# A change to a kernel

A Trainium2 kernel in Tile. Each change is traced through the code before it is run; then its result is given, and at the end why.

## The inputs

From the reference program:

~~~python
D_MODEL = 1024
BATCH = 1
SEQ = 256
DEPTH = 2
HEAD_DIM = 64
NSA_Q_HEADS = 6
NSA_KV_HEADS = 2
NSA_HPG = NSA_Q_HEADS // NSA_KV_HEADS
NSA_WIDTH = NSA_Q_HEADS * HEAD_DIM
N_BRANCH = 3
NSA_KV_COLS = N_BRANCH * 2 * NSA_KV_HEADS * HEAD_DIM
CMP_BLOCK = 32
CMP_STRIDE = 16
CMP_HIDDEN = 64
SEL_BLOCK = 64
SEL_TOP_N = 16
WINDOW = 512
FORCE_SCORE = 1.0e4
GLA_HEADS = 6
GLA_DK = 32
GLA_DV = 64
GLA_WIDTH = GLA_HEADS * GLA_DV
GLA_GATE_RANK = 16
GLA_GATE_NORM = 16.0
GLA_CHUNK = 64
POOL_WINDOWS = (2, 4, 8, 16)
POOL_GROUPS = 4
POOL_GROUP = 64
POOL_WIDTH = POOL_GROUPS * POOL_GROUP
MIX_WIDTH = NSA_WIDTH + GLA_WIDTH + POOL_WIDTH
SPLIT_SIZES = (NSA_WIDTH, NSA_KV_COLS, NSA_Q_HEADS * N_BRANCH,
               GLA_HEADS * GLA_DK, GLA_HEADS * GLA_DK, GLA_WIDTH, GLA_GATE_RANK, GLA_WIDTH,
               POOL_WIDTH)
P_IN = sum(SPLIT_SIZES)
D_FF = 4 * D_MODEL
ROPE_THETA = 500000.0
ROPE_DIM = HEAD_DIM // 4
Q_BLOCK = 128
SEL_Q_BLOCK = 32
LN_EPS = 1e-5
CONV_A = 4
def setup_inputs(seed=0):
    out = dict(first_inputs(seed))
    for name, value in second_inputs(seed + 1).items():
        if name != "x":
            out[name + "_2"] = value
    return out
def setup_inputs(seed=0):
    import zlib
    import numpy as np
    out = dict(_drawn_inputs(seed))
    spreads = {}
    factors = {'gla_b_gate': 8.0,
     'gla_norm_g': 8.0,
     'pool_scale': 8.0,
     'l0_lru_b_a_2': 39.829,
     'l0_lru_b_x_2': 8.0,
     'l0_ffn_conv_b_2': 5.399,
     'l1_ssm_conv_b_2': 7.753,
     'l1_ffn_conv_b_2': 8.0,
     'cmp_pos': 4.088}
    for name, (base, spread) in spreads.items():
        noise = np.random.default_rng([zlib.crc32(name.encode()), seed]).standard_normal(out[name].shape)
        drawn = base * np.exp(spread * noise) if base else spread * noise
        out[name] = __import__('jax').numpy.asarray(drawn.astype(out[name].dtype))
    for name, factor in factors.items():
        out[name] = (out[name] * factor).astype(out[name].dtype)
    return out
~~~

## The kernel

This version passes the check below. Parts that the changes do not touch are left out, as marked.

~~~python
from contextlib import ExitStack
import numpy as np
import concourse.bass as bass
import concourse.tile as tile
from concourse import mybir
F32 = mybir.dt.float32
F32R = mybir.dt.float32r
U32 = mybir.dt.uint32
AF = mybir.ActivationFunctionType
OP = mybir.AluOpType
AX = mybir.AxisListType
PSUM = bass.MemoryType.PSUM
# ... lines 13 to 30 left out
def _cols(v):
    return np.ascontiguousarray(np.asarray(v).reshape(-1, 128).T)
OFF = np.cumsum([0, 384, 768, 18, 192, 192, 384, 16, 384, 256])
def _w_in_groups():
    q0, kv0, gt0, gq0, gk0, gv0, gl0, og0, pu0 = OFF[:9]
    kv = lambda b, j, g: list(kv0 + ((b * 2 + j) * 2 + g) * 64 + np.arange(64))
    g_k = [c for b in range(3) for g in range(2) for c in kv(b, 0, g)]
    g_q = [q0 + (g * 3 + h) * 64 + d for h in range(3) for g in range(2) for d in range(64)]
    g_q += [gt0 + (g * 3 + h) * 3 + b for b in range(3) for h in range(3) for g in range(2)]
    g_q += list(gl0 + np.arange(16))
    g_v = [c for b in (1, 2) for g in range(2) for c in kv(b, 1, g)]
    g_gv = list(gv0 + np.arange(384))
    fm = [c for g in range(2) for c in kv(0, 1, g)]
# ... lines 44 to 49 left out
def prep1(i, add, vec):
    x = np.asarray(i["x"])[0]
    add("xT", _row_chunks(x.T, 8)[0])
    for l in range(L):
# ... lines 54 to 74 left out
        bd = np.zeros((2, 128, 128), np.float32)
        for g in range(4):
            s = (g % 2) * 64
            bd[g // 2, s:s + 64, s:s + 64] = pw[g]
        g2 = np.zeros((128, 192), np.float32)
        g2[:16] = np.asarray(i["gla_w_gate2"])[l]
        add(f"sm{l}", np.concatenate([c2, np.concatenate([pos, pos]), bd[0], bd[1], g2], 1))
        b = np.zeros((128, 3), np.float32)
        b[:64] = np.asarray(i["gla_b_gate"])[l].reshape(3, 64).T
# ... lines 84 to 88 left out
def consts1(add):
# ... lines 90 to 92 left out
    bd = np.zeros((128, 128), np.float32)
    bd[:64, :64] = bd[64:, 64:] = 1.0 / 64
    add("ones64", bd)
# ... lines 96 to 143 left out
        yield from all_(f"fupa{l}")
        yield from all_(f"fupb{l}")
        for m in range(8):
            yield f"fdna{l}", m, 1024
            if m % 2 == 0:
                yield f"fdnb{l}", m // 2, 768
class Kern:
    def __init__(self, ctx, tc, a, vecs, nvec):
        self.ctx, self.tc, self.nc, self.a, self.vecs = ctx, tc, tc.nc, a, vecs
        E = ctx.enter_context
        self.const = E(tc.tile_pool(name="const", bufs=1))
        self.wraw = E(tc.tile_pool(name="wraw", bufs=3))
        self.whl = E(tc.tile_pool(name="whl", bufs=6))
        self.pp = E(tc.tile_pool(name="pp", bufs=1, space=PSUM))
        self.gi = 0
        self.nvec = nvec
        self.epst = {}
        self.order, self.raws = weights(a), []
    def tables(self, name, behind=None):
        with self.tc.issue_after(behind.ins) if behind else ExitStack():
            self.nc.scalar.preload_act_table_set(name)
    def eps(self, v):
        if v not in self.epst:
            t = self.const.tile([128, 1], F32, name=f"c{len(self.epst)}")
            self.nc.vector.memset(t, v)
            self.epst[v] = t
        return self.epst[v]
    def cload(self, name, pool=None, eng=None):
        ap = self.a[name]
        t = (pool or self.const).tile(list(ap.shape), F32, name=name)
        (eng or self.nc.sync).dma_start(t, ap)
        return t
    def v(self, name, k=0, p=128):
        o = self.vecs[name] + k
        return self.vec[0:p, o:o + 1]
    BANKS = {"mm": 2, "a": 2, "b": 1, "c": 1, "d": 2}
    GEMM = ("mm", "mm", "a", "a", "b", "c")
    def bank(self, tag="d"):
        return self.pp.tile([128, 512], F32, tag=tag, bufs=self.BANKS[tag], name=tag)
    def mbank(self):
        return self.bank("mm")
    def gbank(self):
        self.gi += 1
        return self.bank(self.GEMM[self.gi % len(self.GEMM)])
    def wchunk(self, ap, piece=1024):
        key, out = self.ready
        assert key == (ap.tensor.name, ap.offset, piece), (key, ap.tensor.name, ap.offset, piece)
        self.advance()
        return out
    def fetch(self):
        nxt = next(self.order, None)
        if nxt:
            name, i, piece = nxt
            ap = self.a[name][i]
            n = ap.shape[-1]
            raw = self.wraw.tile([128, 2048], F32, tag="raw", name="raw")
            self.dma = self.nc.sync.dma_start(raw[:, :n], ap)
            self.raws.append(((ap.tensor.name, ap.offset, piece), raw, n, piece))
    def advance(self):
        nc = self.nc
        if not self.raws:
            return
        key, raw, n, piece = self.raws.pop(0)
        out = []
        for s in range(0, n, piece):
            h = self.whl.tile([128, 1024], F32R, tag="wh", name="wh")[:, :piece]
            l = self.whl.tile([128, 1024], F32R, tag="wl", name="wl")[:, :piece]
            nc.scalar.activation(h, raw[:, s:s + piece], AF.Copy)
            nc.vector.tensor_tensor(l, raw[:, s:s + piece], h, op=OP.subtract)
            out.append((h, l))
        self.ready = key, out
        self.fetch()
    def warm(self, n, x, behind=None):
        with self.tc.issue_after(behind.ins) if behind else ExitStack():
            d = self.bank()
            for _ in range(n):
                self.nc.tensor.matmul(d[:, 0:128], lhsT=x, rhs=x, start=True, stop=True)
    def mm3(self, out, lh, ll, rh, rl, first, last, **kw):
        mm = self.nc.tensor.matmul
# ... lines 223 to 228 stand in the diff
    def layernorm(self, pool, h, g, b, xh, xl, after=None, nd=7):
        nc = self.nc
        V, A = nc.vector, nc.scalar
        nt = lambda name: pool.tile([128, 272], F32, name=name, tag=name, bufs=1)[:, :256]
        z0 = nt("z0")
        csb = pool.tile([128, 272], F32R, name="c", tag="u", bufs=2)[:, :256]
        acc = pool.tile([128, 512], F32, name="acc2", tag="acc2", bufs=1)
        state = {}
        if xh is not None:
            gb = view(self.vec, self.vecs[g], [[1, 8], [8, 2]])
            assert self.vecs[b] == self.vecs[g] + 8
            self.split(*(x[:, :, 256:258] for x in self.X), gb)
        def first(k, y):
            if k == 0:
                V.scalar_tensor_tensor(z0, h[:, 0], ALPHA, y, op0=OP.mult, op1=OP.add)
                cp = self.bank()
                nc.tensor.matmul(cp[:, :256], lhsT=self.ones, rhs=z0, start=True, stop=True)
                A.activation(csb, cp[:, :256], AF.Copy, scale=1.0 / 128)
                V.tensor_tensor(h[:, 0], z0, csb, op=OP.subtract)
            else:
                V.scalar_tensor_tensor(h[:, k], h[:, k], ALPHA, y, op0=OP.mult, op1=OP.add)
        def shift(o):
            nc.tensor.matmul(o, lhsT=self.minus, rhs=csb, start=False, stop=True)
        def add(k, y):
            V.tensor_tensor(h[:, k], y, h[:, k], op=OP.add)
        def head():
            st = state["st"]
            m, m2, rs = nt("m"), nt("z0"), nt("rs")
            self.mrs = m, rs
            A.activation(m2, st[:, 0:256], AF.Square, scale=1.0 / D)
            V.scalar_tensor_tensor(m2, st[:, 256:512], 1.0 / D, m2, op0=OP.mult, op1=OP.subtract)
            A.activation(m, st[:, 0:256], AF.Copy, scale=1.0 / D)
            A.activation(m2, m2, AF.Ln, bias=self.eps(LN_EPS))
            A.activation(rs, m2, AF.Exp, scale=-0.5)
            for k in range(3):
                V.tensor_tensor(h[:, k], h[:, k], m, op=OP.subtract)
        def stats(k):
            if xh is not None:
                A.activation(xh[:, k], h[:, k], AF.Copy, scale=self.v(g, k))
                V.scalar_tensor_tensor(xl[:, k], h[:, k], self.v(g, k), xh[:, k], op0=OP.mult, op1=OP.subtract)
            sq = pool.tile([128, 272], F32, name="sq", tag="sq", bufs=3)[:, :256]
            A.activation(sq, h[:, k], AF.Square)
            if k == 0:
                state["sq"] = sq
            elif k == 1:
                V.tensor_tensor(acc[:, 0:256], h[:, 0], h[:, 1], op=OP.add)
                V.tensor_tensor(acc[:, 256:512], state["sq"], sq, op=OP.add)
            elif k < nd:
                V.tensor_tensor(acc[:, 0:256], acc[:, 0:256], h[:, k], op=OP.add)
                V.tensor_tensor(acc[:, 256:512], acc[:, 256:512], sq, op=OP.add)
            else:
                mm = nc.tensor.matmul
                if k == nd:
                    state["st"] = self.bank()
                    mm(state["st"], lhsT=self.ones, rhs=acc, start=True, stop=False, skip_group_check=True)
                st = state["st"]
                mm(st[:, 0:256], lhsT=self.ones, rhs=h[:, k], start=False, stop=k == 7, skip_group_check=True)
                last = mm(st[:, 256:512], lhsT=self.ones, rhs=sq, start=False, stop=k == 7, skip_group_check=True)
                if k == 7:
                    if xh is None:
                        self.warm(WARM, self.ones, last)
                    head()
        def finish():
            m, rs = self.mrs
            for k in range(8):
                V.scalar_tensor_tensor(h[:, k], h[:, k], self.v(g, k), rs, op0=OP.mult, op1=OP.mult)
                if xh is not None:
                    A.activation(xh[:, k], h[:, k], AF.Identity, bias=self.v(b, k))
                    V.scalar_tensor_tensor(xl[:, k], h[:, k], self.v(b, k), xh[:, k], op0=OP.add, op1=OP.subtract)
                else:
                    A.activation(h[:, k], h[:, k], AF.Identity, bias=self.v(b, k))
                    after(k)
                if k + 3 < 8:
                    V.tensor_tensor(h[:, k + 3], h[:, k + 3], m, op=OP.subtract)
            if xh is not None:
                for k in range(8):
                    A.activation(h[:, k], h[:, k], AF.Identity, bias=self.v(b, k))
        return first, shift, add, stats, finish
# ... lines 307 to 319 left out
        V, A = self.nc.vector, self.nc.scalar
# ... lines 321 to 327 left out
    def first_block(self, h, after, late):
        with ExitStack() as c:
# ... lines 330 to 351 left out
            self.S = self.c1.tile([64, 3, 3, 128], F32, name="S")
# ... lines 353 to 362 left out
            for l in range(L):
                with ExitStack() as c2:
                    self.p1 = c2.enter_context(tc.tile_pool(name="p1", bufs=1))
                    self.w1 = c2.enter_context(tc.tile_pool(name="w1", bufs=2))
                    finish = self.mix1(l, h, xh, xl, finish)
                with ExitStack() as c2:
                    self.p1 = c2.enter_context(tc.tile_pool(name="p1f", bufs=1))
                    self.w1 = c2.enter_context(tc.tile_pool(name="w1f", bufs=2))
                    finish = self.ffn1(l, h, xh, xl, after, finish)
            finish()
    def mix1(self, l, h, xh, xl, finish):
        nc, a, p1, w1, k1 = self.nc, self.a, self.p1, self.w1, self.k1
        mm = nc.tensor.matmul
        tr = lambda out, in_: nc.tensor.transpose(out, in_, self.ident[:in_.shape[0], :in_.shape[0]])
        V, A = nc.vector, nc.scalar
# ... lines 378 to 384 left out
        rst = p1.tile([64, 768], F32, name="rst", tag="kT")
        icnt = p1.tile([128, 512], F32, name="icnt", tag="vsb")
# ... lines 387 to 390 left out
        def stage(i):
            if l == 0:
                with self.tc.issue_after(self.dma.ins):
# ... lines 394 to 421 left out
        def behind(f, *args):
            with self.tc.issue_after(self.pe.ins):
# ... lines 424 to 444 left out
        def to_T(dst, src):
            for j in range(3):
                b = self.bank()
                for t in range(2):
                    tr(b[:, t * 128:t * 128 + 128], src[:, t, 2 * j:2 * j + 2].rearrange("p a b -> p (a b)"))
# ... lines 450 to 454 left out
        qT = p1.tile([128, 3, 256], F32, name="qT", tag="qT")
# ... lines 456 to 458 left out
        gq = p1.tile([64, 3, 256], F32, name="gq", tag="gq")
        gk = p1.tile([64, 3, 256], F32, name="gk", tag="gk")
        def ev_g(p, ps):
            s, b = self.normed(ps) if l else (ps, None)
            for i, t in enumerate((gq, gk)):
# ... lines 464 to 482 left out
        def gates():
            b = self.bank()
            for t in range(2):
                tr(b[0:16, t * 128:t * 128 + 128], gsb[:, t, 18:34])
# ... lines 487 to 494 left out
        def pool(p):
            u = up[:, p]
            s2, s4, s8 = (w1.tile([128, 512], F32, name="P", tag="P", bufs=3) for _ in range(3))
# ... lines 498 to 517 left out
        def front():
            G.extend(self.gla_front(l, gq, gk, glT, wg2, rst))
            for p in range(2):
                pool(p)
        kT = p1.tile([128, 3, 256], F32, name="kT", tag="kT")
# ... lines 523 to 528 left out
        def blocks():
            to_T(kT, ksb)
            for j, src in enumerate((kT[:, 0], vcT)):
# ... lines 532 to 554 left out
        def compressed():
            cb = self.bank()
            for g in range(2):
                mm(cb[g * 64:g * 64 + 64, 0:15], lhsT=w2[0:64], rhs=hx[0:64, g * 15:g * 15 + 15], start=True, stop=True)
            vb = self.bank()
            for g in range(2):
                mm(vb[0:96, g * 64:g * 64 + 64], lhsT=self.hxz[64:128, g], rhs=w2[64:128], start=True, stop=True)
                A.activation(self.kcb[g * 64:g * 64 + 64, g * 16:g * 16 + 15], cb[g * 64:g * 64 + 64, 0:15], AF.Copy)
            A.activation(vc, vb[0:96, 0:128], AF.Copy)
        vsb = p1.tile([128, 2, 256], F32, name="vsb", tag="vsb")
        gv = p1.tile([128, 2, 384], F32, name="gv", tag="tb")
        gos = p1.tile([128, 3, 256], F32, name="gos", tag="gos")
        tok(3, lambda t, ps: A.activation(gv[:, t], ps[:, :384], AF.Copy), {0: front, 5: lambda: to_T(qT, qsb)})
        tok(0, lambda t, ps: A.activation(ksb[:, t].rearrange("p a b -> p (a b)"), ps[:, :384], AF.Copy),
            {2: pooled, 6: lambda: self.gla_ends(gq, G)})
# ... lines 570 to 587 left out
        nsa = self.nsa(l, qT, kT, vsb, vc, sg, mh, ml)
# ... lines 589 to 592 left out
        tok(2, lambda t, ps: A.activation(vsb[:, t], ps[:, :256], AF.Copy), {0: last_gla, 2: step, 4: step, 6: step})
# ... lines 594 to 602 left out
    def gemm(self, chunks, nk, per, xh, xl, sink, shift=None, N=256, bank=None, between=None):
# ... lines 604 to 612 left out
                        if between and k in (1, 4):
                            between()
                    if m and shift:
                        shift(o)
                    sink(m, o)
                    m += 1
    def ffn1(self, l, h, xh, xl, after, finish):
        nc, a, p1, w1 = self.nc, self.a, self.p1, self.w1
        V, A = nc.vector, nc.scalar
        hh = p1.tile([128, 32, 256], F32R, name="hh", tag="hh")
        hl = p1.tile([128, 32, 256], F32R, name="hl", tag="hl")
        px = self.gemm_x(a[f"wupa{l}"])
        finish()
        def relu2(m, o, **kw):
            r = w1.tile([128, 256], F32, name="r", tag="r")
            v = w1.tile([128, 256], F32, name="v", tag="v")
            A.activation(r, o, AF.Relu, **kw)
            V.tensor_tensor(v, r, r, op=OP.mult)
            self.split(hh[:, m], hl[:, m], v)
        for m in range(4):
            t, b = self.normed(px[m])
            relu2(m, t, scale=-1.0, bias=b)
        self.gemm(a[f"wupb{l}"], 8, 2, xh, xl, lambda m, o: relu2(4 + m, o), bank=self.gbank)
        nxt = (xh, xl) if l < L - 1 else (None, None, after)
        first, shift, add, stats, finish = self.layernorm(self.nrm, h, f"ln2_g{l}", f"ln2_b{l}", *nxt)
        for m in range(8):
            o = self.gbank()[:, :256]
            for half in range(2):
                pcs = self.wchunk(a[f"wdn{l}"][m * 2 + half])
                for j in range(16):
                    k = half * 16 + j
                    wh, wl = pcs[j // 8]
                    s = slice((j % 8) * 128, (j % 8) * 128 + 128)
                    self.mm3(o, wh[:, s], wl[:, s], hh[:, k], hl[:, k], k == 0, k == 31 and not m)
            if m:
                shift(o)
            first(m, o)
            stats(m)
        return finish
    def sigm_from_neg(self, out, nx):
        A = self.nc.scalar
        A.activation(out, nx, AF.Exp)
        A.activation(out, out, AF.Ln, bias=1.0)
        A.activation(out, out, AF.Exp, scale=-1.0)
    def nsa(self, l, qT, kT, vsb, vc, sg, mh, ml):
        nc, p1, w1 = self.nc, self.p1, self.w1
        mm, V, A = nc.tensor.matmul, nc.vector, nc.scalar
        tr = lambda out, in_: nc.tensor.transpose(out, in_, self.ident)
        nm = self.k1["nmask"]
        gp = [slice(g * 64, g * 64 + 64) for g in range(2)]
        qs = [slice(t * 128, t * 128 + 128) for t in range(2)]
        state, o = {}, {}
        def compressed(t):
            P = w1.tile([128, 6, 16], F32, name="pc", tag="pc")
            sc = self.bank("b")
            for h in range(3):
                mm(sc[:, h * 32:h * 32 + 32], lhsT=qT[:, h, qs[t]], rhs=self.kcb, start=True, stop=True)
            V.scalar_tensor_tensor(P, sc[:, 0:96].rearrange("p (s n) -> p s n", n=16), 0.125,
                                   view(nm, 384 + 16 * t, [[0, 6], [1, 16]]), op0=OP.mult, op1=OP.add)
            m = w1.tile([128, 6], F32, name="cm", tag="cm")
            V.tensor_reduce(m, P, axis=AX.X, op=OP.max)
            V.tensor_scalar(m, m, -1.0e25, None, op0=OP.max)
            V.tensor_tensor(P, P, view(m, 0, [[1, 6], [0, 16]]), op=OP.subtract)
            A.activation(P, P, AF.Exp)
            V.tensor_reduce(m, P, axis=AX.X, op=OP.add)
            V.tensor_scalar(m, m, 1e-30, None, op0=OP.max)
            V.reciprocal(m, m)
            V.tensor_tensor(m, m, sg[:, t, 0:6], op=OP.mult)
            V.tensor_tensor(P, P, view(m, 0, [[1, 6], [0, 16]]), op=OP.mult)
            state["c", t] = P
        def compressed_T(t):
            ct = self.bank("b")
            tr(ct[0:96, 0:128], state["c", t].rearrange("p s n -> p (s n)"))
            for h in range(3):
                r = slice(h * 32, h * 32 + 32)
                A.activation(self.cTb[r, h], ct[r, 0:128], AF.Copy)
        def begin(t):
            o[t] = self.bank("c")
            mm(o[t][:, 0:384], lhsT=vc, rhs=self.cTb.rearrange("p h q -> p (h q)"), start=True, stop=False,
# ... lines 692 to 705 stand in the diff
                    V.tensor_tensor_reduce(P[g][:, c], sp[g][:, c], nm[:, 128 * t:128 * t + W], scale=-0.125,
                                           scalar=3.0e38, op0=OP.add, op1=OP.min, accum_out=m[:, b, g:g + 1])
                    A.activation(P[g][:, c], P[g][:, c], AF.Exp, scale=-1.0, bias=m[:, b, g:g + 1],
                                 accum_out=sm[:, b, g:g + 1])
            V.reciprocal(sm, sm)
            V.tensor_tensor(sm, sm, view(sg, t * 18 + 6 + 2 * h, [[6, 2], [1, 2]]), op=OP.mult)
            for g in range(2):
                for b in range(2):
                    c = slice(b * W, b * W + W)
                    V.tensor_scalar(P[g][:, c], P[g][:, c], sm[:, b, g:g + 1], None, op0=OP.mult)
            state[t, h] = P
# ... lines 717 to 739 stand in the diff
        scores(0, 0)
        yield
        scores(0, 1)
        yield
        compressed_T(0)
        compressed(1)
        yield
        heads = [(t, h) for t in range(2) for h in range(3)]
        for i, (t, h) in enumerate(heads):
            transposes(t, h)
            yield
            if h == 0:
                begin(t)
            outputs(t, h)
            if h == 2:
                end(t)
            if i + 2 < 6:
                scores(*heads[i + 2])
            if i == 1:
                compressed_T(1)
            yield
    def gla_front(self, l, gq, gk, glT, wg2, rst):
        nc, p1, w1, k1 = self.nc, self.p1, self.w1, self.k1
        mm, V, A = nc.tensor.matmul, nc.vector, nc.scalar
        x = p1.tile([64, 3, 256], F32, name="gx", tag="ta")
        y = p1.tile([64, 3, 256], F32, name="gy", tag="gy")
        e = p1.tile([64, 3, 256], F32, name="ge", tag="ge")
        kt = p1.tile([128, 2, 192], F32, name="gkt", tag="gkt")
        dc = p1.tile([64, 3, 4], F32, name="dc", tag="dc")
        f = lambda z: z.rearrange("p a t -> p (a t)")
        for p in range(3):
            b = self.bank()[0:64, :256]
            mm(b, lhsT=wg2[:, p * 64:p * 64 + 64], rhs=glT, start=True, stop=True)
            A.activation(x[:, p], b, AF.Identity, bias=self.v(f"bg{l}", p, 64))
        A.activation(y, x, AF.Abs)
        A.activation(y, y, AF.Exp, scale=-1.0)
        A.activation(y, y, AF.Ln, bias=1.0)
        V.scalar_tensor_tensor(x, x, 0.0, y, op0=OP.min, op1=OP.subtract)
        V.tensor_tensor_scan(f(y), rst, f(x), 0.0, op0=OP.mult, op1=OP.add)
        A.activation(e, y, AF.Exp, scale=1.0 / 16)
        V.tensor_copy(dc, view(e, 63, [[256, 3], [64, 4]]))
        V.scalar_tensor_tensor(e, gq, 32.0 ** -0.5, e, op0=OP.mult, op1=OP.mult)
        A.activation(x, y, AF.Exp, scale=-1.0 / 16)
        V.tensor_tensor(x, gk, x, op=OP.mult)
        ke = gq
        V.tensor_tensor(ke.rearrange("p a (c t) -> p (a c) t", t=64), view(y, 63, [[64, 12], [0, 64]]),
                        y.rearrange("p a (c t) -> p (a c) t", t=64), op=OP.subtract)
        A.activation(ke, ke, AF.Exp, scale=1.0 / 16)
        V.tensor_tensor(ke, gk, ke, op=OP.mult)
        return e, x, kt, dc
    def gla_ends(self, ke, G):
        b = self.bank()
        for t in range(2):
            for p in range(3):
                self.nc.tensor.transpose(b[:, t * 192 + p * 64:t * 192 + p * 64 + 64], ke[:, p, t * 128:t * 128 + 128],
                                         self.ident[0:64, 0:64])
        self.nc.scalar.activation(G[2].rearrange("p a t -> p (a t)"), b[:, 0:384], AF.Copy)
    def gla_back(self, l, G, gv, gos):
        nc, p1, w1, k1 = self.nc, self.p1, self.w1, self.k1
        mm, V, A = nc.tensor.matmul, nc.vector, nc.scalar
        qd, ki, kt, dc = G
        S = self.S
        az = self.asb
        def states():
            for n in range(3):
                b = self.bank("b" if n == 2 else "d")
                r = slice((n % 2) * 64, (n % 2) * 64 + 64)
                for p in range(3):
                    mm(b[0:64, p * 128:p * 128 + 128], lhsT=kt[r, n // 2, p * 64:p * 64 + 64],
                       rhs=gv[r, n // 2, p * 128:p * 128 + 128], start=True, stop=True)
                for i in range(2):
                    d = slice(i * 32, i * 32 + 32)
                    o = S[d, n, :, i * 64:i * 64 + 64]
                    ds = b[d, 0:384].rearrange("p (a v) -> p a v", a=3)[:, :, i * 64:i * 64 + 64]
                    if n == 0:
                        V.tensor_copy(o, ds)
                    else:
                        V.tensor_tensor(o, S[d, n - 1, :, i * 64:i * 64 + 64], view(dc[d], n, [[4, 3], [0, 64]]), op=OP.mult)
# ... lines 818 to 828 left out
        def outputs(t):
            q = slice(t * 128, t * 128 + 128)
            o = self.bank()
            for p in range(3):
                c = slice(p * 128, p * 128 + 128)
                for i in range(2):
                    h = 2 * p + i
                    mm(o[i * 64:i * 64 + 64, c], lhsT=gv[:, t, h * 64:h * 64 + 64], rhs=az[:, h], start=p == 0, stop=False,
                       skip_group_check=True)
            for p in range(3):
                for ch in range(2):
                    n = 2 * t + ch
                    if n:
                        mm(o[:, p * 128 + ch * 64:p * 128 + ch * 64 + 64], lhsT=S[:, n - 1, p], rhs=qd[:, p, n * 64:n * 64 + 64],
                           start=False, stop=ch == 1, skip_group_check=True)
# ... lines 844 to 857 left out
        on = lambda f, t: lambda: f(t)
# ... lines 859 to 862 left out
def prep2(i, add, vec):
    g = lambda n: np.asarray(i[n + "_2"])
    add("metaT", _row_chunks(g("meta_tokens").T, 8)[0])
    for l in range(2):
        for n in ("mix_pre_norm", "mix_post_norm", "ffn_pre_norm", "ffn_post_norm"):
            vec(f"{n}{l}", _cols(g(f"l{l}_{n}")))
        cw, cb = g(f"l{l}_ffn_conv_w"), g(f"l{l}_ffn_conv_b")
        for j in range(3):
            vec(f"fcw{j}{l}", _cols(cw[j]))
        vec(f"fcb{l}", _cols(cb))
# ... lines 873 to 879 left out
    q = 2048 + np.array([(kv * 8 + h) * 64 + d for h in range(8) for kv in range(2) for d in range(64)])
# ... lines 881 to 885 left out
    rows = 1024 + np.array([(kv * 8 + h) * 64 + d for h in range(8) for kv in range(2) for d in range(64)])
# ... lines 887 to 899 left out
    vec("sinkm", np.repeat(s.reshape(2, 8).T, 16, 0))
# ... lines 901 to 913 left out
    vec("dsk", np.repeat(g("l1_d_skip").reshape(16, 2).T, 64, 0))
# ... lines 915 to 919 left out
def consts2(add):
# ... lines 921 to 932 left out
    t = np.repeat(sl.reshape(2, 8).T, 16, 0)
# ... lines 934 to 940 left out
class Kern2(Kern):
    def run(self, out):
# ... lines 943 to 962 left out
        after, done = self.prenorm(h, lambda k: v2[:, w + k:w + k + 1], 0)
# ... lines 964 to 967 left out
        for l in range(2):
# ... lines 969 to 971 left out
            with ExitStack() as c2:
                self.p1 = c2.enter_context(tc.tile_pool(name=f"mx{l}", bufs=1))
                self.w1 = c2.enter_context(tc.tile_pool(name=f"mw{l}", bufs=2))
# ... lines 975 to 980 left out
            with ExitStack() as c2:
                self.p1 = c2.enter_context(tc.tile_pool(name=f"ff{l}", bufs=1))
                self.w1 = c2.enter_context(tc.tile_pool(name=f"fw{l}", bufs=2))
# ... lines 984 to 1067 left out
    def ffn2(self, l, h, rs, lo, lo2, feed):
        nc, a, p1, w1 = self.nc, self.a, self.p1, self.w1
        V, A = nc.vector, nc.scalar
# ... lines 1071 to 1102 left out
        for j in range(2, NF):
# ... lines 1104 to 1107 left out
            for wh, wl in self.wchunk(a[f"fupb{l}"][j - 2]):
                o.append(self.gbank()[:, :N])
# ... lines 1110 to 1132 left out
    def gemm8(self, chunks, xh, xl, N, sink, bank=None):
# ... lines 1134 to 1152 left out
    def conv4(self, y, o, pre, t):
        self.nc.scalar.activation(y, o, AF.Identity, scale=self.v(f"{pre}cw3", t), bias=self.v(f"{pre}cb", t))
# ... lines 1155 to 1159 left out
        V, A = nc.vector, nc.scalar
        e, w, ln = (tmp[:, i] for i in range(3))
        A.activation(e, x, AF.Abs)
        A.activation(e, e, AF.Exp, scale=-1.0)
# ... lines 1164 to 1169 left out
    def griffin(self, h, rs, feed):
        nc, a, p1, w1 = self.nc, self.a, self.p1, self.w1
        V, A, mm = nc.vector, nc.scalar, nc.tensor.matmul
# ... lines 1173 to 1179 left out
        tr = p1.tile([128, 8, T2], F32, name="ltr", tag="ltr")
# ... lines 1181 to 1189 left out
        sp = p1.tile([128, 8], F32, name="lsp")
        o = self.vecs["lam"]
        V.tensor_scalar(sp, self.vec[:, o:o + 8], -1.0, None, op0=OP.mult)
        last = self.softplus(sp, p1.tile([128, 4, 8], F32, name="lst"))
        V.tensor_scalar(sp, sp, -4.0, None, op0=OP.mult)
# ... lines 1195 to 1200 left out
        with self.tc.issue_after(self.last.ins), self.tc.issue_after(last.ins):
# ... lines 1202 to 1204 left out
        def lru_gates(k):
            ti = w1.tile([128, T2], F32, name="lti", tag="ll1", bufs=3)
            for j, dst in ((0, tr[:, k]), (1, ti)):
# ... lines 1208 to 1212 left out
            return A.activation(tt[:, k], tr[:, k], AF.Tanh, scale=sp[:, k:k + 1], bias=sp[:, k:k + 1])
        def lru(k):
            l1 = w1.tile([128, T2], F32, name="ll1", tag="ll1", bufs=3)
            A.activation(l1, tt[:, k], AF.Ln, scale=-1.0, bias=1.0)
            A.activation(tt[:, k], tt[:, k], AF.Ln, scale=-0.5, bias=self.eps(1e-37))
            V.tensor_tensor(l1, tt[:, k], l1, op=OP.subtract)
            A.activation(l1, l1, AF.Exp, scale=0.5)
            V.tensor_tensor(l1, l1, xc[:, k], op=OP.mult)
            A.activation(tr[:, k], tr[:, k], AF.Exp, scale=sp[:, k:k + 1], bias=sp[:, k:k + 1])
            V.tensor_tensor_scan(l1, tr[:, k], l1, 0.0, op0=OP.mult, op1=OP.add)
            V.tensor_tensor(l1, l1, gt[:, k], op=OP.mult)
            self.split(X[0][:, k], X[1][:, k], l1)
        def ev_x(m, o):
            self.conv4(xc[:, m], o, "l", m)
            self.last = lru_gates(m)
        self.gemm8(a["ain"][2:6], *Z, T2, ev_x, self.gbank)
        kT = p1.tile([128, T2], F32, name="akT")
        vT = p1.tile([128, T2], F32, name="avT")
        qT = p1.tile([128, 8, T2], F32, name="aqT")
        vA = p1.tile([128, 2, 128], F32, name="avA")
        vM = p1.tile([32, 128], F32, name="avM")
        vz = p1.tile([128, 32], F32, name="avz")
        nc.gpsimd.memset(vz, 0.0)
        def ev_qkv(m, o):
            if m == 0:
                A.activation(kT[0:64, 0:128], o[0:64, 144:272], AF.Copy)
                A.activation(kT[0:64, 128:256], o[0:64, 16:144], AF.Copy)
                A.activation(kT[0:64, 256:272], o[0:64, 0:16], AF.Copy)
                A.activation(kT[64:128], o[64:128], AF.Copy)
            elif m == 1:
                A.activation(vT, o, AF.Copy)
                b = self.bank()
                for j in range(2):
                    nc.tensor.transpose(b[:, j * 128:j * 128 + 128], vT[:, 16 + 128 * j:144 + 128 * j], self.ident)
                for kv in range(2):
                    kp = slice(kv * 64, kv * 64 + 64)
                    V.tensor_copy(vz[kp, kv * 16:kv * 16 + 16], vT[kp, 0:16])
                nc.tensor.transpose(b[0:32, 256:384], vz, self.ident)
                A.activation(vA.rearrange("p a b -> p (a b)"), b[:, 0:256], AF.Copy)
                A.activation(vM, b[0:32, 256:384], AF.Copy)
            else:
                A.activation(qT[:, m - 2], o, AF.Copy, scale=slope[:, 18 + m - 2:19 + m - 2])
        for c in range(5):
            self.gemm8(a["ain"][6 + c:7 + c], *Z, T2, lambda m, o: ev_qkv(2 * c + m, o), self.gbank if c < 3 else None)
            with self.tc.issue_after(self.last.ins):
                if c == 1:
                    self.tables("natural_log_exp_and_others")
                for k in range(2 * c - 2, 2 * c) if c else ():
                    lru(k)
        yb = [p1.tile([128, 8, T2], F32R, name=f"yb{i}", tag=t) for i, t in enumerate(("lxc", "ltr"))]
        qM = p1.tile([128, 8, 16], F32, name="aqM")
        V.tensor_copy(qM, qT[:, :, 0:16])
        def softmax(P, m, hs, nsk, scales):
            n = P.shape[1]
            V.tensor_tensor(m[:, 0, :, :n], m[:, 0, :, :n], hs, op=OP.mult)
            V.tensor_tensor(m[:, 0, :, :n], m[:, 0, :, :n], nsk, op=OP.min)
            V.tensor_tensor(m[:, 1, :, :n], m[:, 0, :, :n], nsk, op=OP.subtract)
            A.activation(m[:, 1, :, :n], m[:, 1, :, :n], AF.Exp)
            for i in range(n):
                for kv in range(2):
                    A.activation(P[:, i, kv], P[:, i, kv], AF.Exp, scale=scales(kv, i), bias=m[:, 0, kv, i:i + 1],
                                 accum_out=m[:, 2, kv, i:i + 1])
            V.tensor_tensor(m[:, 2, :, :n], m[:, 2, :, :n], m[:, 1, :, :n], op=OP.add)
            V.reciprocal(m[:, 2, :, :n], m[:, 2, :, :n])
            for i in range(n):
                for kv in range(2):
                    V.tensor_scalar(P[:, i, kv], P[:, i, kv], m[:, 2, kv, i:i + 1], None, op0=OP.mult)
        def scores(P, sc, b, m):
            V.tensor_tensor_reduce(P, sc, b, scale=-0.125, scalar=3.0e38, op0=OP.add, op1=OP.min, accum_out=m)
        KP = [slice(kv * 64, kv * 64 + 64) for kv in range(2)]
        def attend(blk, hb, par):
            W = 272 if blk else 144
            q0 = 16 + 128 * blk
            bt = [bias[:, 144:416], bias[:, 576:848]] if blk else [bias[:, 0:144], bias[:, 432:576]]
            keys = [slice(0 if blk else 128, 272), slice(0, W)]
            P = p1.tile([128, 4, 2, T2], F32, name="aP", tag=("az0", "az1")[par])
            P = view(P, 0, [[2 * W, 4], [W, 2], [1, W]])
            m = w1.tile([128, 3, 2, 4], F32, name="am", tag="am")
            per = 1 if blk else 2
# ... lines 1292 to 1300 stand in the diff
            hv = lambda t, o: view(t, o + hb * 4, [[8, 2], [1, 4]])
            softmax(P, m, hv(slope, 0), hv(ns, 0), lambda kv, i: -SLOPES[kv * 8 + hb * 4 + i])
            nb = 2 if blk else 1
            PM = w1.tile([32, 512], F32, name="aPM", tag="aPM")
            pm = self.bank("b")
            for i in range(4):
                nc.tensor.transpose(pm[0:32, i * 128:i * 128 + 128], view(P, (2 * i + 1) * W - 16, [[1, 32]]), self.ident)
            A.activation(PM, pm[0:32], AF.Copy)
            for i0 in range(0, 4, per):
                pt = self.bank("b")
                for i in range(per):
                    for kv in range(2):
                        for j in range(nb):
                            c = ((i * 2 + kv) * nb + j) * 128
                            k0 = kv * 16 + j * 128
                            nc.tensor.transpose(pt[:, c:c + 128], P[:, i0 + i, kv, k0:k0 + 128], self.ident)
                A.activation(view(P, 2 * i0 * W, [[1, 512]]), pt, AF.Copy)
            o = self.bank("c")
            mm(o, lhsT=vM, rhs=PM, start=True, stop=False, skip_group_check=True)
            for i in range(4):
                for j in range(nb):
                    for kv in range(2):
                        vv = vA[:, (1 - j, j)[kv] if blk else 0, KP[kv]]
                        mm(o[KP[kv], i * 128:i * 128 + 128], lhsT=vv, rhs=view(P, 2 * (i // per * per) * W + ((i % per * 2 + kv) * nb + j) * 128, [[1, 128]]),
                           start=False, stop=j == nb - 1, skip_group_check=True)
            ov = o.rearrange("p (a t) -> p a t", a=4)
            s = slice(hb * 4, hb * 4 + 4)
            self.split(yb[0][:, s, q0:q0 + 128], yb[1][:, s, q0:q0 + 128], ov)
        def attend_meta():
            P = w1.tile([128, 1, 2, 16], F32, name="aPq", tag="aPq")
            m = w1.tile([128, 3, 2, 4], F32, name="am", tag="am")
            sc = [self.bank(t) for t in ("a", "d")]
            for kv in range(2):
                mm(sc[kv][:, 0:16], lhsT=qM[KP[kv]].rearrange("p a b -> p (a b)"), rhs=kT[KP[kv], (256, 0)[kv]:(272, 16)[kv]],
                   start=True, stop=True)
            for kv in range(2):
                scores(P[:, 0, kv], sc[kv][:, 0:16], bias[:, 416:432], m[:, 0, kv, 0:1])
            hv = lambda t, o: view(t, o, [[1, 2], [1, 1]])
            softmax(P, m, hv(slope, 16), hv(ns, 16), lambda kv, i: slope[:, 26 + kv:27 + kv])
            pt = self.bank("b")
            nc.tensor.transpose(pt[0:32, 0:128], P.rearrange("p a b c -> p (a b c)"), self.ident)
            PM = w1.tile([32, 512], F32, name="aPM", tag="aPM")
            A.activation(PM[:, 0:128], pt[0:32, 0:128], AF.Copy)
            o = self.bank("c")
            mm(o[:, 0:128], lhsT=vM, rhs=PM[:, 0:128], start=True, stop=True)
            ov = o[:, 0:128].rearrange("p (a t) -> p a t", a=8)
            self.split(yb[0][:, :, 0:16], yb[1][:, :, 0:16], ov)
        with self.tc.issue_after(self.last.ins):
            for hb in range(2):
                for blk in (1, 0):
                    attend(blk, hb, 1 - blk)
            attend_meta()
        self.gemm_2(a["aoutx"], *X, T2, lambda m, o: feed(m, o, True, False))
        self.gemm8(a["aouta"], *X, T2, lambda m, o: feed(2 + m, o, True, False))
        self.gemm8(a["aoutb"], *yb, T2, lambda m, o: feed(m, o, False, True))
    def mamba(self, h, rs, feed):
        nc, a, p1, w1 = self.nc, self.a, self.p1, self.w1
        V, A, mm, tr = nc.vector, nc.scalar, nc.tensor.matmul, nc.tensor.transpose
        X = self.X
        Z = [p1.tile([128, 8, T2], F32R, name=f"sz{i}") for i in range(2)]
        lo = 14
        cut = lambda z: [x[:, :, lo:] for x in z]
        dram = self.ctx.enter_context(self.tc.tile_pool(name="scr", bufs=1, space=bass.MemoryType.DRAM))
        tri = self.cload("stri", p1)
        rst = self.cload("srst", p1)
        mh = [X, Z]
        g0 = [self.bank(t)[:, :T2] for t in ("b", "a", "a", "c", "mm")]
        self.gemm_k(a["bina"], 640, X, g0)
        na = p1.tile([128, 1], F32, name="sna")
        A.activation(na, self.v("alog"), AF.Exp)
        V.tensor_scalar(na, na, -1.0, None, op0=OP.mult)
        dt = p1.tile([128, T2], F32, name="sdt")
        V.tensor_tensor(dt, g0[0], rs, op=OP.mult)
        A.activation(dt, dt, AF.Identity, bias=self.v("dtb"))
        self.last = self.softplus(dt, w1.tile([128, 4, T2], F32, name="sst_", tag="scsb", bufs=1))
        da = p1.tile([128, T2], F32, name="sda")
        cs = p1.tile([128, T2], F32, name="scs")
        V.tensor_scalar(da, dt, na, None, op0=OP.mult)
        V.tensor_tensor_scan(cs, rst, da, 0.0, op0=OP.mult, op1=OP.add)
# ... lines 1380 to 1389 left out
        for c in range(2):
            tr(b[:, c * 64:c * 64 + 64], cs[0:64, 16 + 128 * c:144 + 128 * c], self.ident[0:64, 0:64])
        tr(b[0:16, 128:192], cs[0:64, 0:16], self.ident[0:64, 0:64])
# ... lines 1393 to 1406 left out
        def silu(dst, x):
            with self.tc.issue_after(self.last.ins):
                self.silus.append(A.activation(dst, x, AF.Silu))
# ... lines 1410 to 1420 left out
        def decays(g):
# ... lines 1422 to 1426 left out
            with self.tc.issue_after(self.last.ins if g == 1 else self.silus[-1].ins):
# ... lines 1428 to 1434 left out
                W = w1.tile([128, 2, 4, 128], F32, name="sW", tag="sW")
                W0 = w1.tile([16, 4, 16], F32, name="sW0", tag="sW0")
                for c in range(2):
                    for i in range(4):
                        A.activation(W[:, c, i], csb[:, i, 16 + 128 * c:144 + 128 * c], AF.Relu, scale=-1.0,
# ... lines 1440 to 1442 left out
                A.activation(W, W, AF.Exp, scale=-1.0)
# ... lines 1444 to 1446 left out
            self.decay.append((W, W0, e2))
        NORM = range(4, 12)
        def group(g):
# ... lines 1450 to 1481 left out
            for n in STEPS if g < 7 else LAST:
                slots.setdefault(6 * g + 6 + n, []).append(stages)
# ... lines 1484 to 1486 left out
        def step(n):
            with self.tc.issue_after(self.pe.ins):
                for stages in slots.get(n, ()):
                    next(stages, None)
        def ssd(g, B, C, x, zz, yb, W, W0, e2):
            cb = self.bank("b")
            for c in range(2):
                s = slice(16 + 128 * c, 144 + 128 * c)
                mm(cb[:, c * 128:c * 128 + 128], lhsT=B[:, s], rhs=C[:, s], start=True, stop=True)
            mm(cb[0:16, 256:272], lhsT=B[:, 0:16], rhs=C[:, 0:16], start=True, stop=True)
            cm = w1.tile([128, 272], F32, name="scm", tag="scm", bufs=1)
            V.tensor_tensor(cm[:, 0:256].rearrange("p (c l) -> p c l", c=2), cb[:, 0:256].rearrange("p (c l) -> p c l", c=2),
                            view(tri, 0, [[0, 2], [1, 128]]), op=OP.mult)
            V.tensor_tensor(cm[0:16, 256:272], cb[0:16, 256:272], tri[0:16, 0:16], op=OP.mult)
            V.tensor_tensor(W, W, view(cm, 0, [[128, 2], [0, 4], [1, 128]]), op=OP.mult)
# ... lines 1502 to 1504 left out
            for c in range(2):
                for j in range(2):
                    tr(xt[:, c * 256 + j * 128:c * 256 + j * 128 + 128], x[:, j, 16 + 128 * c:144 + 128 * c], self.ident)
# ... lines 1508 to 1513 left out
            for j in range(2):
                tr(xt0[0:16, j * 128:j * 128 + 128], x[:, j, 0:16], self.ident)
            tr(xt0[0:16, 256:384], B[:, 0:16], self.ident)
            tr(xt0[:, 384:512], B[:, 16:144], self.ident)
# ... lines 1518 to 1542 left out
            for q in range(2):
                for c in range(2):
                    for e in range(2):
                        mm(yd[e * 64:e * 64 + 64, q * 256 + c * 128:q * 256 + c * 128 + 128],
                           lhsT=xd[:, c, 2 * q + e], rhs=W[:, c, 2 * q + e], start=True, stop=True)
# ... lines 1548 to 1594 left out
def _pack(i):
# ... lines 1596 to 1598 left out
    for prep, consts, name in ((prep1, consts1, "vec1"), (prep2, consts2, "vec2")):
        parts, n = [], [0]
        def vec(name, v):
            vecs[name] = n[0]
            parts.append(np.asarray(v))
# ... lines 1604 to 1607 left out
        nvec.append(n[0])
# ... lines 1609 to 1625 left out
~~~

## The check

Each version is built for the chip and then run in the instruction-level simulator with its race detector on. The run must end, and the outputs must be finite and agree with the reference within bounds. A version can fail by a data race, a semaphore race, a deadlock, NaN or inf, wrong values, a read of memory that it has not written, or a refusal by the build. The simulator fills memory that was never written with NaN and refuses most reads of bytes that still belong to an earlier tile. Tile gives a tile its slot at its first write; tiles of one tag take their slots in the order in which the code first writes them, while other ready work may be reordered; a deadlock over slots is found when the kernel is built. The race detector takes semaphore waits and drains, with what follows from them, as order. Queue order serves between TensorE's matmuls and transposes, except in the row-tile case below; on another engine it does not order a compute instruction's write after an earlier compute instruction's read, whatever the distance. It also counts as data races, when nothing orders them, two engines on one PSUM bank and 32-partition quadrant, reads included; two matmuls from different row tiles of one tiling mode into one bank and quadrant; and two Pool instructions in which different Q7 cores both read or both write the same 16 partitions, the cores being counted from each operand's start partition. A wait on an engine's compute instruction covers its earlier compute instructions. Most reads of SBUF or PSUM bytes last written under another tensor's name are refused, padding included.

## Change 1, to the kernel above

~~~diff
--- before.py
+++ after.py
@@ -223,6 +223,9 @@
         mm(out, lhsT=lh, rhs=rh, start=first, stop=False, **kw)
         mm(out, lhsT=lh, rhs=rl, start=False, stop=False, **kw)
         self.pe = mm(out, lhsT=ll, rhs=rh, start=False, stop=last, **kw)
+    def pair(self, f):
+        with self.tc.issue_after(f(1).ins):
+            f(0)
     def split(self, xh, xl, x):
         self.nc.scalar.activation(xh, x, AF.Copy)
         self.nc.vector.tensor_tensor(xl, x, xh, op=OP.subtract)
@@ -692,14 +695,14 @@
                skip_group_check=True)
         def scores(t, h):
             W = 128 * (t + 1)
-            sp = [self.bank(x) for x in ("a", "d")]
+            sp = [self.bank(x) for x in ("dd", "cb", "ad", "ad", "ad", "ad")[3 * t + h]]
             P = (w1.tile([128, 512], F32, name="P", tag="P", bufs=3),
                  p1.tile([128, 512], F32, name="Pg", tag=f"tb{(h + t) % 2}"))
             m = w1.tile([128, 2, 2], F32, name="m2", tag="m2", bufs=4)
             sm = w1.tile([128, 2, 2], F32, name="s2", tag="s2", bufs=4)
             for b in range(2):
-                for g in range(2):
-                    mm(sp[g][:, b * W:b * W + W], lhsT=qT[gp[g], h, qs[t]], rhs=kT[gp[g], 1 + b, 0:W], start=True, stop=True)
+                self.pair(lambda g: mm(sp[g][:, b * W:b * W + W], lhsT=qT[gp[g], h, qs[t]], rhs=kT[gp[g], 1 + b, 0:W],
+                                       start=True, stop=True))
             for b in range(2):
                 for g in range(2):
                     c = slice(b * W, b * W + W)
@@ -717,23 +720,30 @@
         def transposes(t, h):
             W, nb = 128 * (t + 1), 2 * (t + 1)
             P, PT = state[t, h], []
-            pt = self.bank("b")
-            for g in range(2):
-                if g and t:
-                    pt = self.bank("d")
-                o = g * 2 * W * (1 - t)
-                for j in range(nb):
-                    tr(pt[:, o + j * 128:o + j * 128 + 128], P[g][:, j * 128:j * 128 + 128])
-                PT.append(p1.tile([128, 512], F32, name="PT", tag=("gq", "gk")[g]))
-                A.activation(PT[g][:, :2 * W], pt[:, o:o + 2 * W], AF.Copy)
+            if t == 0:
+                pt = self.bank("b")
+                for g in range(2):
+                    for j in range(2):
+                        tr(pt[:, g * 256 + j * 128:g * 256 + j * 128 + 128], P[g][:, j * 128:j * 128 + 128])
+                T = p1.tile([128, 512], F32, name="PT", tag=("gq", "gk")[h % 2])
+                A.activation(T, pt, AF.Copy)
+                PT = [T[:, 0:256], T[:, 256:512]]
+            else:
+                for g in range(2):
+                    pt = self.bank("bd"[g])
+                    for j in range(nb):
+                        tr(pt[:, j * 128:j * 128 + 128], P[g][:, j * 128:j * 128 + 128])
+                    PT.append(p1.tile([128, 512], F32, name="PT", tag=("gq", "gk")[g]))
+                    A.activation(PT[g], pt, AF.Copy)
             state[t, h] = PT
         def outputs(t, h):
             nb, PT = 2 * (t + 1), state[t, h]
             for j in range(nb):
                 b, kb = j // (t + 1), j % (t + 1)
-                for g in range(2):
-                    mm(o[t][gp[g], h * 128:h * 128 + 128], lhsT=vsb[:, kb, b * 128 + g * 64:b * 128 + g * 64 + 64],
-                       rhs=PT[g][:, j * 128:j * 128 + 128], start=False, stop=j == nb - 1, skip_group_check=True)
+                self.pair(lambda g: mm(o[t][gp[g], h * 128:h * 128 + 128],
+                                       lhsT=vsb[:, kb, b * 128 + g * 64:b * 128 + g * 64 + 64],
+                                       rhs=PT[g][:, j * 128:j * 128 + 128], start=False, stop=j == nb - 1,
+                                       skip_group_check=True))
         def end(t):
             self.split(mh[:, 5:8, qs[t]], ml[:, 5:8, qs[t]], o[t][:, 0:384].rearrange("p (h q) -> p h q", h=3))
         compressed(0)
@@ -1292,9 +1302,8 @@
             for i0 in range(0, 4, per):
                 sc = [self.bank(t) for t in ("a", "d")]
                 for i in range(per):
-                    for kv in range(2):
-                        mm(sc[kv][:, i * W:i * W + W], lhsT=qT[KP[kv], hb * 4 + i0 + i, q0:q0 + 128],
-                           rhs=kT[KP[kv], keys[kv]], start=True, stop=True)
+                    self.pair(lambda kv: mm(sc[kv][:, i * W:i * W + W], lhsT=qT[KP[kv], hb * 4 + i0 + i, q0:q0 + 128],
+                                            rhs=kT[KP[kv], keys[kv]], start=True, stop=True))
                 for i in range(per):
                     for kv in range(2):
                         scores(P[:, i0 + i, kv], sc[kv][:, i * W:i * W + W], bt[kv], m[:, 0, kv, i0 + i:i0 + i + 1])
~~~

### Trace

1. The hunks, in order.
- Hunk 1 adds `pair(f)`: it traces `f(1)`, then traces `f(0)` under `issue_after(f(1).ins)`. The g=1 matmul now comes before the g=0 matmul on TensorE.
- Hunk 2, `scores`: the PSUM tags of `sp` become `("dd", "cb", "ad", "ad", "ad", "ad")[3 * t + h]`, and the score matmuls go through `pair`.
- Hunk 3, `transposes`: for t=0, four transposes go into one "b" bank, followed by one 512-column copy into `T`, tag "gq" or "gk" by `h % 2`. For t=1 the banks are `"bd"[g]`. `outputs` goes through `pair`.
- Hunk 4, `attend`: the score matmuls into `sc` (tags "a", "d") go through `pair`.

2. `pair` itself. The lambda returns the result of `mm`, and `.ins` is read from such a result in `self.pe.ins` and in `behind.ins` for `last = mm(...)`. The lambda is called inside the same loop trip, so `b`, `j`, `kb` and `i` hold their current values. The edge runs from `f(1)` to `f(0)`, the direction of trace order, so it cannot form a cycle alone.

3. Bank order in `scores`. `BANKS` gives mm 2, a 2, b 1, c 1, d 2, eight banks, and no new tag appears. The call order is `compressed(0)`, `scores(0,0)`, `scores(0,1)`, `compressed_T(0)`, `compressed(1)`, then the head loop.
- `compressed(0)`: `sc` takes b and is freed after the `scalar_tensor_tensor` into `P`.
- `scores(0,0)`: "dd". `sp[1]` is written first and takes one d slot, `sp[0]` takes the other. The order of first writes is opposite to the order of the `tile()` calls, and slots follow first writes, so both tiles get a slot.
- `scores(0,1)`: "cb", so `sp[0]` is c and `sp[1]` is b. `sp[1]` waits for the reader of `sc`, which is traced earlier.
- `compressed_T(0)`: `ct` takes b after the two `tensor_tensor_reduce` reads of `sp[1]`.

4. Can `scores(0,0)` wait for ever on the two d slots? The reduce of `sp[1]` does not depend on `sp[0]`, and the b=1 matmul into `sp[1]` is only traced behind the b=0 matmul into `sp[0]`; it does not depend on it. A cycle needs an earlier d tile whose reader is traced after this point and depends on it. `nsa` is a generator stepped from `tok(2, ...)` beside `last_gla`. In `gla_back`, `states` takes d tiles and reads each within the same trip of `n`. The readers of `o = self.bank()` in the GLA `outputs`, the bank used by `tok`, and the interleaving are left out. In the printed lines no d tile is held across a `yield`.

5. Does `sp[0]` on c collide with `o[0]`? `begin(0)` takes `o[0] = self.bank("c")` at i=0, traced after `scores(0,1)`. The readers of `sp[0]` are two reduces into `P[0]`, a tile of tag "P" with `bufs=3`. `scores(0,0)` holds one "P" slot, `scores(0,1)` the second, and `scores(0,2)` the third. None of these needs `o[0]`, so c is released, and `o[0]` waits on that release. `scores(0,2)` runs while `o[0]` is live and uses "ad", not c. From index 2 on the tags equal the old pair, so c stays with `o[t]`.

6. The "tb" slots. `P[1]` has tag `tb{(h + t) % 2}`: (0,0) tb0, (0,1) tb1, (0,2) tb0, (1,0) tb1, (1,1) tb0, (1,2) tb1. The reduce of `sp[1]` in `scores(0,1)` frees b and needs tb1, which is free at that point. `transposes(0,0)` needs b after `ct` and after `sc` of `compressed(1)`, and it frees tb0 before `scores(0,2)` writes there. Each wait points to an earlier-traced instruction.

7. Row tiles in `scores`. `qT[gp[0]]` starts at partition 0 and `qT[gp[1]]` at 64, two row tiles with K=64, each writing all 128 PSUM partitions. The Trainium skill, PSUM — Partial Sum Buffer, states that different row tiles must not write one bank at the same time. `sp[0]` and `sp[1]` are live together, so they sit in different banks in all six cases, "dd" included. Across calls: `sp[1]` of (0,0) holds a d slot from row tile 64, and a later d tile is `sp[1]` of (0,2). Any reuse of a slot comes after the release, which follows the VectorE reduces, which waited on the matmuls. That chain of semaphores gives the order. The same chain covers b (`sc`, `sp[1]`, `ct`) and c (`sp[0]`, `o[0]`).

8. Flags in `scores`. Each matmul has `start=True, stop=True`. Columns are 0:128 and 128:256 for t=0, and 0:256 and 256:512 for t=1. The same skill page states that a first matmul clears the written-bits of the bank but leaves the data, so the b=0 scores survive the b=1 matmul.

9. `transposes`, t=0. W=128, so `P[g]` is written over 0:256, and the reads cover j=0,1, columns 0:256. Destinations are 0, 128, 256 and 384, which fill all 512 columns, so `A.activation(T, pt, AF.Copy)` reads only written bytes. ScalarE may read PSUM, and the copy follows all four transposes as a read after write. `T` is [128, 512] fp32, 2048 bytes, below the 3072 bytes of `gq` [64, 3, 256], so the tags do not grow.

10. Slots of "gq" and "gk", one each in `p1`. (0,0) takes gq, (0,1) gk, (0,2) gq, then (1,0) takes gq and gk. `T` of (0,2) waits for `outputs(0,0)`, and `PT[0]` of (1,0) waits for `outputs(0,2)`. Both are traced earlier. The original `gq` is last read in `gla_ends` and `gk` in `gla_front`, before `nsa`.

11. `outputs`, t=0: nb=2, j=0 gives b=0, kb=0, and j=1 gives b=1, kb=0. `PT[g][:, j*128:...]` is `T` column g*256 + j*128, the transpose of `P[g][:, j*128:...]`, which is branch b=j. For t=1, nb=4, each bank and each `PT[g]` is filled over 0:512. The two matmuls of a pair use full 128-row operands and write partitions 64:128 and 0:64, which are different quadrants. `begin` carries the only `start=True` and covers 128 partitions by 0:384, so every later matmul adds. The swap changes no element's summation order. The Trainium skill, TensorE: Matmul & The Clock Gate, states that matmuls start and complete in program order, which puts `begin` first.

12. `attend`. `sc[0]` is on a and `sc[1]` on d, in different banks for the two row tiles. For blk=0, W=144 and the columns are 0:144 and 144:288. For blk=1 they are 0:272. `sc[1]` is now written first, and it needs only a d slot freed by earlier reduces.

13. Weighing. No printed line gives a certain fault. The riskiest new access is `scores(0,0)` on "dd", two row tiles on one tag. It is closed by `"d": 2` in `BANKS`, which gives the two live tiles separate banks. The possible fault left is a slot deadlock if left-out code holds a d, b or c tile across a step of `nsa`, which the printed lines do not show. The forecast is a pass.

Verdict before the run: it passes the check (chance of passing: 80 in 100).

### Result

The version passed the check.

## Why change 1 passed

A near version failed with a data race:

~~~text
PsumBankConflict: PSUM bank conflict (core 0): PE WRITE(d_1025) and the earlier PE WRITE(d_1025) both use PSUM bank 1, partitions 0-31, and nothing orders them: the earlier instruction is PE instruction #497 and engine PE is only synchronized with PE instructions through #468. PSUM collision: two Tensor Engine matmuls from different row tiles (stationary operands at SBUF partitions 64 and 0, tiling mode 64x128) write the same PSUM bank quadrant (partitions 0-127 and 0-127) without ordering. The PE array runs different row tiles of one tiling mode concurrently; on trn2 this is NRT error 1004 (PSUM_COLLISION) at 4 or more fp32 columns per matmul and silently wrong sums at 1-2 columns.
[cut]
~~~

From that version to this one:

~~~diff
--- before.py
+++ after.py
@@ -696,6 +696,5 @@
         def scores(t, h):
             W = 128 * (t + 1)
-            sp = [self.bank(x) for x in ("a", "d")] if t else [self.bank()]
-            sp = [sp[g % len(sp)][:, g * 2 * W * (1 - t):][:, :2 * W] for g in range(2)]
+            sp = [self.bank(x) for x in ("dd", "cb", "ad", "ad", "ad", "ad")[3 * t + h]]
             P = (w1.tile([128, 512], F32, name="P", tag="P", bufs=3),
                  p1.tile([128, 512], F32, name="Pg", tag=f"tb{(h + t) % 2}"))
~~~

The weak point is the score matmuls in `scores`. `qT[gp[0]]` starts at partition 0 and `qT[gp[1]]` at 64: two row tiles, each writing PSUM partitions 0-127. The rule stands in the message and in the Trainium skill, PSUM — Partial Sum Buffer: different row tiles of one tiling mode must not write one bank and quadrant at once, and TensorE queue order does not separate them.

The near version took `[self.bank()]` for t=0, one "d" tile, and gave g=0 columns 0:256 and g=1 columns 256:512 of it. Disjoint columns do not help. The message shows two PE writes to `d_1025` from stationary partitions 64 and 0, likely the two matmuls of `self.pair` in `scores(0, 0)`, g=1 first. The edge from `issue_after` orders issue only and adds no semaphore.

The line `sp = [self.bank(x) for x in ("dd", "cb", "ad", "ad", "ad", "ad")[3 * t + h]]` makes two tiles on every call. Both are live together and so occupy two banks; "dd" fits because `BANKS` gives `"d": 2`. The kernel before the change was protected by its two tiles on "a" and "d". The message gives error 1004 for such a collision on trn2; no chip run was made.

The trace in hindsight. Step 7 decided it: two row tiles, two live tiles, separate banks, "dd" included. The near version's race confirms that this was the real risk. One clause of step 12 is too narrow: in the first two rounds (`i0` = 0 and 1) of the first call of `attend` the d slot of `sc[1]` is freed by the readers of an earlier d tile, such as the copies out of `b = self.bank()` in `ev_qkv`, and not by earlier reduces; its conclusion stands. Step 4 rested on left-out lines (the bank used by `tok`, the readers in the GLA `outputs`, the interleaving), and step 10 placed the last reads of `gq` and `gk` "before `nsa`" partly on left-out lines. The pass settles those doubts and the one in step 13: the build found no slot deadlock. Behaviour on a chip: not run.

To carry over. When the PSUM banks of matmuls whose operands start at different partitions (0 and 64) are reassigned or packed, check that each row tile gets its own PSUM tile and that the tag has enough `bufs`; disjoint columns of one bank and an `issue_after` edge do not separate them.
